# A change to a kernel

A Trainium2 kernel in raw Bass. Each change is traced through the code before it is run; then its result is given, and at the end why.

## The inputs

From the reference program:

~~~python
D_MODEL = 1024
BATCH = 1
SEQ = 256
DEPTH = 2
CHUNK = 64
N_A = DEPTH // 2
N_B = DEPTH - N_A
N_DENSE = (DEPTH + 1) // 2
N_MOE = DEPTH // 2
GMLP_CHUNK = 128
A_FFN = 6 * D_MODEL
A_HALF = A_FFN // 2
A_GROUPS = 8
A_GROUP_DIM = A_HALF // A_GROUPS
B_HEAD_DIM = 64
B_HEADS = D_MODEL // B_HEAD_DIM
Q_BLOCK = 128
D_FF = ((8 * D_MODEL // 3 + 255) // 256) * 256
N_EXPERTS = 8
TOP_K = 2
D_EXPERT = 7 * D_MODEL // 2
RMS_EPS = 1e-6
NEG_INF = -1e30
HEAD_DIM = 64
ROT_DIM = HEAD_DIM // 4
ROPE_THETA = 500000.0
DIL_GROUPS = ((128, 1), (512, 4), (2048, 16))
HEADS_PER_DIL_GROUP = 2
N_HEADS_A = len(DIL_GROUPS) * HEADS_PER_DIL_GROUP
N_HEADS_B = 6
N_HEADS_M = 4
MOBA_BLOCK = 256
MOBA_TOPK = 3
MOBA_Q_CHUNK = 32
N_MEM = 256
D_FF_2 = 4 * D_MODEL
N_BRANCH = 3
WIDTH_A = N_HEADS_A * HEAD_DIM
WIDTH_A_OUT = HEADS_PER_DIL_GROUP * HEAD_DIM
WIDTH_B = N_HEADS_B * HEAD_DIM
WIDTH_M = N_HEADS_M * HEAD_DIM
D_IN = 3 * WIDTH_A + 3 * WIDTH_B + WIDTH_M + N_BRANCH * D_MODEL
def setup_inputs(seed=0):
    out = dict(first_inputs(seed))
    for name, value in second_inputs(seed + 1).items():
        if name != "x":
            out[name + "_2"] = value
    return out
def setup_inputs(seed=0):
    import zlib
    import numpy as np
    out = dict(_drawn_inputs(seed))
    spreads = {}
    factors = {'a_v_norm_g': 3.173,
     'kv_norm_g': 8.0,
     'kv_b_f': 3.658,
     'k_norm_g': 3.925,
     'b_norm_g': 4.478,
     'q_norm_g': 8.0,
     'norm_mix_2': 3.945,
     'norm_mem_2': 8.0}
    for name, (base, spread) in spreads.items():
        noise = np.random.default_rng([zlib.crc32(name.encode()), seed]).standard_normal(out[name].shape)
        drawn = base * np.exp(spread * noise) if base else spread * noise
        out[name] = jnp.asarray(drawn.astype(out[name].dtype))
    for name, factor in factors.items():
        out[name] = (out[name] * factor).astype(out[name].dtype)
    return out
~~~

## The kernel

This version passes the check below. Parts that the changes do not touch are left out, as marked.

~~~python
from contextlib import ExitStack
import concourse.bass as bass
from concourse import mybir
F32 = mybir.dt.float32
F32R = mybir.dt.float32r
BF16 = mybir.dt.bfloat16
I32 = mybir.dt.int32
U32 = mybir.dt.uint32
ALU = mybir.AluOpType
ACT = mybir.ActivationFunctionType
AX = mybir.AxisListType
P = 128
S = 256
NT = S // P
D = 1024
KC = D // P
BANK = 512
EPS = 1e-6
DEPTH = 2
HD = 64
# ... lines 21 to 26 left out
HEADS = D // HD
N_EXP = 8
# ... lines 29 to 33 left out
W_A, W_B, W_M = 384, 384, 256
# ... lines 35 to 44 left out
C_ID, C_TRI, C_IOTA, C_ONES, C_COS = 0, 128, 256, 384, 640
# ... lines 46 to 50 left out
G_K, G_Q, G_BF, G_L = 48, 49, 50, 51
N_SML = G_L + DEPTH * 3 * KC
GATES = [0, 1, 4, 5, 2, 3]
QKVG = [("kv", 0), ("kv", 1), ("bi", 0), ("bi", 1), ("kv", 2), ("kv", 3), ("bi", 2), ("bi", 3)]
# ... lines 55 to 99 left out
T_NUM, T_BANK, T_PREV = {}, {}, {}
def number_fills():
    last = [None, None]
    for where, keys in (("first", T_FIRST), ("layer", T_LAYER)):
        if where == "layer":
            last = [None, None]
        for n, k in enumerate(keys):
            bank = k[-1] % 2
# ... lines 108 to 126 left out
def expert_units():
    keys = []
# ... lines 129 to 147 left out
def items_layer():
    out = []
    for t in range(NT):
        a = []
        for hh in range(H_A):
            tiles = []
            for g, (diag, off) in enumerate(((CAUSAL, NEAR), (D4, D4OFF), (D16, D16OFF))):
                head = 2 * g + hh
# ... lines 156 to 158 left out
             for h in range(H_B)]
        m = [(H_A + h, [(12 + h, 6 + h // 2, kt, ("m", h), None, None) for kt in range(NT)])
             for h in range(H_M)]
        if t == 0:
            out += [(t, a), (t, b)]
        else:
            out += [(t, a[0:1]), (t, a[1:2]), (t, b[0:3]), (t, b[3:6])]
# ... lines 166 to 173 stand in the diff
            w_layer, out):
    ctx = ExitStack()
    with ctx:
        def sb(name, shape, dt=F32):
            return ctx.enter_context(nc.sbuf_tensor(name, shape, dt))
        def sem(name):
            return ctx.enter_context(nc.semaphore(name))
        raw = sb("raw", [P, RING, UNIT])
# ... lines 182 to 185 left out
        x_hi = sb("x_hi", [P, KC, S], F32R)
        x_lo = sb("x_lo", [P, KC, S], F32R)
        t_hi = sb("t_hi", [P, KC, S], F32R)
        t_lo = sb("t_lo", [P, KC, S], F32R)
        gu = sb("gu", [P, NT, BANK])
        pr = sb("pr", [P, NT, BANK])
        arena = sb("arena", [P, 6 * NT * D])
        qz = sb("qz", [P, HEADS, S])
        kT = sb("kT", [P, KC, S])
        cst = sb("cst", [P, N_CST])
# ... lines 196 to 204 stand in the diff
        rs = sb("rs", [P, 2 * HEADS])
        rsn = sb("rsn", [P, len(LATE), NT])
        ssv = sb("ssv", [P, NT, NA])
        nmx = sb("nmx", [P, 2, 8])
        sums = sb("sums", [P, NT, HEADS])
        rsum = sb("rsum", [P, NT, HEADS])
        npass_i = sb("npass_i", [P, 1], I32)
        ident = cst[:, C_ID:C_ID + P]
# ... lines 213 to 215 left out
        ones = cst[:, C_ONES:C_ONES + P]
        ones2 = cst[:, C_ONES:C_ONES + S]
        mask_f = gu[:, :, :].rearrange("p t n -> p (t n)")[:, 0:N_MASK * P]
        def slab(n, width=NT * D, at=0):
            return arena[:, n * NT * D + at:n * NT * D + at + width]
        v_a = slab(0, NT * A_HALF).rearrange("p (t n) -> p t n", t=NT)
        gv_b = slab(3, A_HALF)
        wsT = slab(4, A_GROUPS * P, at=D).rearrange("p (g i) -> p g i", g=A_GROUPS)
        ws = slab(5, A_GROUPS * P).rearrange("p (g j) -> p g j", g=A_GROUPS)
        wsr = slab(5).rearrange("p (t g i) -> p t g i", t=NT, g=A_GROUPS)
        k_t = slab(0).rearrange("p (t n) -> p t n", t=NT)
        v_t = slab(1).rearrange("p (t n) -> p t n", t=NT)
# ... lines 228 to 238 stand in the diff
        dispg = slab(0, NT * SLOTS, at=D + 256).rearrange("p (t n) -> p t n", t=NT)
        comb = slab(0, S, at=D + 512)
        ye = slab(1, D)
        lg = slab(1, NT * 8, at=D).rearrange("p (t n) -> p t n", t=NT)
        mx8 = slab(1, NT * 8, at=D + 16).rearrange("p (t n) -> p t n", t=NT)
        mi8 = slab(1, NT * 8, at=D + 32).bitcast(U32).rearrange("p (t n) -> p t n", t=NT)
        mif = slab(1, NT * 8, at=D + 48).rearrange("p (t n) -> p t n", t=NT)
# ... lines 246 to 259 left out
        Y = ctx.enter_context(nc.psum_tensor("Y", [P, 4, BANK], F32))
        U = ctx.enter_context(nc.psum_tensor("U", [P, 2, BANK], F32))
        T = ctx.enter_context(nc.psum_tensor("T", [P, 2, BANK], F32))
# ... lines 263 to 266 left out
        def pair(n):
            return [U[:, t, :] for t in range(NT)] if n % 2 == 0 else [Y[:, t, :] for t in range(NT)]
        side = [Y[:, NT + t, :] for t in range(NT)]
# ... lines 270 to 279 left out
        s_rest = sem("s_rest")
# ... lines 281 to 284 left out
        s_wf = sem("s_wf")
        s_wr = sem("s_wr")
# ... lines 287 to 289 left out
        s_zero = sem("s_zero")
# ... lines 291 to 295 left out
        t_filled = sem("t_filled")
        t_split = sem("t_split")
        t_done = sem("t_done")
# ... lines 299 to 303 left out
        proj_out = sem("proj_out")
        hid_act = sem("hid_act")
        hid_ready = sem("hid_ready")
        v_ready = sem("v_ready")
        sp_v = sem("sp_v")
        sp_a = sem("sp_a")
        h_done = sem("h_done")
        v_step = sem("v_step")
        f_diag = sem("f_diag")
# ... lines 313 to 318 stand in the diff
        p_turned = sem("p_turned")
        pT_a = sem("pT_a")
        pT_v = sem("pT_v")
        pv_done = sem("pv_done")
        gate_tile0 = sem("gate_tile0")
        bi_tile0 = sem("bi_tile0")
        o0_turned = sem("o0_turned")
# ... lines 326 to 330 left out
        r_wr = sem("r_wr")
# ... lines 332 to 361 left out
        def filled(key, l=None):
            n = T_NUM[key] + 1
            return n if l is None else l * N_TL + n
# ... lines 365 to 367 left out
        def proj(key, l=None):
            n = PROJ[key] + 1
            return n if l is None else l * N_PL + n
# ... lines 371 to 376 left out
        def xr_no(key, l=None):
            n = XRS[key] + 1
            return n if l is None else l * 2 + n
        def rs_no(key, l=None):
            n = LATE[key] + 1
            return n if l is None else l * 3 + n
        def h_no(stage, t, l=None):
            n = H_STAGE[stage] * NT + t + 1
            return n if l is None else l * (2 * NT) + n
# ... lines 386 to 391 stand in the diff
            return rsn[:, LATE[key], t:t + 1]
        def sums_no(key, l=None):
            n = ["ad", "fd", "bo", "wo", "md"].index(key) + 1
            return n if l is None else l * 2 + n
        def item_no(i, l=None):
            return i + 1 if l is None else l * N_I2 + N_I1 + i + 1
        def pj_no(br, t, l):
# ... lines 399 to 409 left out
        def _(sp):
            sp.dma_start(ident, cst_d[:, C_ID:C_ID + P]).then_inc(s_const, 16)
            sp.dma_start(h[:, 0, :], x[0, 0:P, :]).then_inc(s_x[0], 16)
            sp.dma_start(sml[:, :], sml_d).then_inc(s_const, 16)
            for u in range(N_FIRST):
                if u == 1:
                    sp.dma_start(h[:, 1, :], x[0, P:S, :]).then_inc(s_x[1], 16)
# ... lines 417 to 442 left out
                sp.wait_ge(xr_ready, xr_no("M") + DEPTH * 2 + t + 1)
                sp.dma_start(out[0, t * P:(t + 1) * P, :], xr[:, t, :]).then_inc(s_out, 16)
            sp.wait_ge(s_out, NT * 16)
        @block.gpsimd
        def _(pool):
            pool.wait_ge(loaded[1], 16)
            pool.dma_start(gv_b, gv_d.partition_broadcast(P)).then_inc(s_gv, 16)
# ... lines 450 to 457 stand in the diff
            pool.wait_ge(o_done, o_no(1, DEPTH - 1))
            pool.dma_start(gfin, gfin_d.partition_broadcast(P)).then_inc(s_gfin, 16)
        @block.scalar
        def _(act):
            at = [0]
            def hi(u, l=None):
                s = unit_slot(u)
                n = LANDED[u]
                act.wait_ge(loaded[s], n if l is None else l * (N_LAYER // RING * 16) + n)
                if u >= RING:
                    n = u + 1 - RING
                    act.wait_ge(unit_used, n if l is None else l * N_LAYER + n)
                act.activation(w_hi[:, s, :], raw[:, s, :], ACT.Copy).then_inc(hi_ready, 1)
            def ahead(key, l=None):
                end = N_FIRST if l is None else N_FIRST + N_LAYER
                while at[0] < min(UNITS[key] + AHEAD + 1, end):
                    hi(at[0], l)
                    at[0] += 1
# ... lines 476 to 480 left out
            def split_rows(name, dest, gain, l=None, groups=4, start=0):
                for g in range(start, groups):
                    act.wait_ge(t_filled, filled((name, g), l))
# ... lines 484 to 487 left out
                    else:
                        for i in range(4):
                            last = act.activation(dest[:, k0 + i, tok], T[:, b, i * P:(i + 1) * P], ACT.Copy,
                                                  scale=gain[:, k0 + i:k0 + i + 1])
# ... lines 492 to 500 left out
            def evac(key, dest, func, banks, norm, l=None):
# ... lines 502 to 505 left out
                last.then_inc(proj_out, 1)
# ... lines 507 to 529 left out
            def split_hidden(key, chunks, l=None):
                buf = key[1] % 2
                for b in range(chunks // 2):
                    k = (*key, b) if chunks == 4 else key
                    act.wait_ge(t_filled, filled(k, l))
                    d = t_hi[:, 4 * buf + 2 * b:4 * buf + 2 * b + 2, :]
                    act.activation(d.rearrange("p k n -> p (k n)"), T[:, T_BANK[k], :], ACT.Copy).then_inc(t_split, 1)
            def split_o0(dest, chunks, l=None):
                act.wait_ge(o0_turned, 1 if l is None else l + 2)
                for g in range(2):
                    k = slice(4 * g, min(4 * g + 4, chunks))
                    n = k.stop - k.start
                    act.activation(dest[:, k, 0:P], Y[:, g, 0:n * P].rearrange("p (k n) -> p k n", k=n),
                                   ACT.Copy).then_inc(o0_hi, 1)
            def softmax(items, beside, l=None):
                beside(-1)
                for i in range(-1, len(items)):
# ... lines 547 to 554 left out
                    act.wait_ge(mx_ready, item_no(i + 1, l))
# ... lines 556 to 562 left out
            def pT_copy(i, l):
                act.wait_ge(p_turned, item_no(i, l))
                act.activation(pT_sb[:, 0:BANK], U[:, 0, :], ACT.Copy).then_inc(pT_a, 1)
# ... lines 566 to 577 left out
            def spatial():
                for j in range(1, NT * A_GROUPS, 2):
                    t, g = j // A_GROUPS, j % A_GROUPS
                    act.wait_ge(t_filled, filled(("sp", j)))
                    act.activation(v_a[:, t, g * A_GD:(g + 1) * A_GD], T[:, T_BANK["sp", j], 0:A_GD], ACT.Identity,
                                   bias=sml[:, G_BT + g:G_BT + g + 1]).then_inc(sp_a, 1)
# ... lines 584 to 589 left out
            root("KV", NT)
            def evac_part(key, banks):
                name, c = key
                dest = {"kv": (k_t, v_t), "bi": (q_t, gate_t)}[name][c // 2]
                evac(key, lambda t: dest[:, t, c % 2 * BANK:(c % 2 + 1) * BANK],
                     ACT.Sigmoid if name == "bi" and c >= 2 else ACT.Copy, banks, "KV")
            evac_part(QKVG[0], pair(0))
            split_rows("nB", t_hi, gains(G_B), groups=2)
# ... lines 598 to 618 stand in the diff
                                   scale=late("KV", 0)).then_inc(gate_tile0, 1)
                if AHEAD1[i + 1]:
                    ahead(AHEAD1[i + 1])
            softmax(ITEMS1, beside1)
            ahead(("bi", 3, 1))
            act.wait_ge(unit_used, used(("bi", 3, 1)))
            act.activation(gate_t[:, 1, BANK:2 * BANK], side[1], ACT.Sigmoid, scale=late("KV", 1)).then_inc(proj_out, 1)
            split_rows("oT", x_hi, None, start=2)
# ... lines 627 to 629 left out
            act.activation(gw[:, :, 1:2], gw[:, :, 0:1], ACT.Exp).then_inc(r_exp, 1)
            act.wait_ge(unit_used, N_FIRST)
            act.sem_inc(e_used, RING)
            def gather_hi(e, b, n):
                act.wait_ge(e_gath, n)
                act.activation(x_hi[:, 4 * b:4 * b + 4, tokens(e)], Y[:, 3 - b, :].rearrange("p (k n) -> p k n", k=4),
                               ACT.Copy).then_inc(e_ghi, 1)
# ... lines 637 to 641 left out
            with act.Fori(0, npass) as ps:
# ... lines 643 to 647 left out
                def e_hi_next():
# ... lines 649 to 652 left out
                    act.activation(w_hi[:, s, :], e_raw(k), ACT.Copy).then_inc(e_hi, 1)
# ... lines 654 to 663 left out
                for g in range(N_STEP):
# ... lines 665 to 677 left out
                    act.activation(t_hi[:, 4 * (g % 2):4 * (g % 2) + 4, 0:SLOTS],
                                   T[:, g % 2, :].rearrange("p (k n) -> p k n", k=4), ACT.Copy).then_inc(e_thi, 1)
# ... lines 680 to 687 left out
            for l in range(DEPTH):
# ... lines 689 to 709 left out
                def ahead_gate(b):
                    key, hf = gate_unit(b)
# ... lines 712 to 738 left out
        def _(dve):
            at = [0]
            steps = [0]
            def order(ins):
                steps[0] += 1
                ins.then_inc(v_step, 1)
                dve.wait_ge(v_step, steps[0])
# ... lines 746 to 749 left out
            def ahead(key, l=None):
                end = N_FIRST if l is None else N_FIRST + N_LAYER
                while at[0] < min(UNITS[key] + AHEAD + 1, end):
                    lo(at[0], l)
                    at[0] += 1
# ... lines 755 to 797 left out
            def gated(key, other, l=None):
                if key != ("au", 0):
                    ahead((*key, 1), l)
                if key[1] > 0:
                    before = (key[0], key[1] - 1)
# ... lines 803 to 822 left out
            def split_hidden(key, chunks, l=None):
                buf = key[1] % 2
                for b in range(chunks // 2):
# ... lines 826 to 828 left out
                    dve.tensor_tensor(t_lo[:, sl, :].rearrange("p k n -> p (k n)"), T[:, T_BANK[k], :],
                                      t_hi[:, sl, :].rearrange("p k n -> p (k n)").bitcast(F32),
                                      ALU.subtract).then_inc(t_done, 1)
# ... lines 832 to 848 left out
            def softmax(items, beside, finish, l=None):
                for i in range(-1, len(items)):
                    if i >= 0:
                        n = sum(len(o[1]) for o in items[i][1]) * P
                        dve.wait_ge(p_turned, item_no(i, l))
                        dve.tensor_copy(pT_sb[:, BANK:n], U[:, 1, 0:n - BANK]).then_inc(pT_v, 1)
                    if i + 1 < len(items):
                        outs = items[i + 1][1]
                        w = len(outs[0][1]) * P
                        dve.wait_ge(l_filled, item_no(i + 1, l))
# ... lines 859 to 864 left out
                    if i >= 0 and (i + 1 == len(items) or items[i + 1][0] != items[i][0]):
                        dve.wait_ge(pv_done, item_no(i, l))
# ... lines 867 to 883 left out
            for c in range(NA):
                ahead(("av", c, 1))
                if c == 3:
                    for i in range(2):
                        dve.wait_ge(t_filled, filled(("wsT", i)))
                        dve.tensor_copy(wsT[:, 4 * i:4 * i + 4, :].rearrange("p g n -> p (g n)"),
                                        T[:, T_BANK["wsT", i], :]).then_inc(t_done, 1)
                    dve.wait_ge(t_done, filled(("wsT", 1)))
                    dve.memset(wsT[HD:P, :, 0:HD], 0.0)
                dve.wait_ge(proj_out, proj(("av", c)))
# ... lines 894 to 904 left out
            dve.tensor_copy(identb[:, :], ident).then_inc(s_bf, 1)
            dve.tensor_copy(maskb[:, :, :].rearrange("p m n -> p (m n)"), mask_f).then_inc(s_bf, 1)
            dve.wait_ge(s_bf, 2)
            dve.wait_ge(s_rest, 16)
            order(dve.tensor_reduce(ss[:, :], ssv[:, :, :], AX.X, ALU.add))
            dve.tensor_scalar(var[:, 0:NT], ss[:, :], 1.0 / A_HALF, EPS, ALU.mult, ALU.add).then_inc(n_var, 1)
            inverse(NT, "V")
            for t in range(NT):
                dve.tensor_scalar(wsr[:, t, :, :].rearrange("p g i -> p (g i)"), wsT[:, :, :].rearrange("p g i -> p (g i)"),
                                  rs[:, t:t + 1], None, ALU.mult).then_inc(v_ready, 1)
            ahead(("au", 0, 1))
            for j in range(0, NT * A_GROUPS, 2):
                t, g = j // A_GROUPS, j % A_GROUPS
                dve.wait_ge(t_filled, filled(("sp", j)))
                dve.tensor_scalar(v_a[:, t, g * A_GD:(g + 1) * A_GD], T[:, T_BANK["sp", j], 0:A_GD],
                                  sml[:, G_BT + g:G_BT + g + 1], None, ALU.add).then_inc(sp_v, 1)
            dve.wait_ge(sp_v, A_GROUPS * NT // 2)
            dve.wait_ge(sp_a, A_GROUPS * NT // 2)
            dve.sem_inc(t_done, NT * A_GROUPS)
# ... lines 924 to 926 left out
            row_scale(h, "F")
            dve.wait_ge(rs_ready, rs_no("F"))
            mlp("fu", "fd", NF, 2, 1, None)
            add_and_split(("fd", NF - 2), ("fd", NF - 1), ("kv", 0, 0), "nKV", gains(G_KV))
            after_h("F")
            row_scale(h, "KV")
            dve.wait_ge(rs_ready, rs_no("KV"))
# ... lines 934 to 944 stand in the diff
                    last = dve.tensor_reduce(var[:, t * HEADS:(t + 1) * HEADS],
                                             sq_t[:, t, :].rearrange("p (o d) -> p o d", d=HD), AX.X, ALU.add)
                order(last)
                dve.tensor_scalar(var[:, :], var[:, :], 1.0 / HD, EPS, ALU.mult, ALU.add).then_inc(n_var, 1)
                ahead(after)
                inverse(2 * HEADS, key)
                for t in range(NT):
                    r3 = rows[:, t, :].rearrange("p (o d) -> p o d", d=HD)
                    last = dve.tensor_tensor(r3, r3, rs[:, t * HEADS:(t + 1) * HEADS].unsqueeze(2).to_broadcast([P, HEADS, HD]),
                                             ALU.mult)
                last.then_inc(v_ready, 1)
            ahead(("kv", 0, 1))
            split_rows("nB", t_hi, t_lo, gains(G_B), groups=2)
# ... lines 958 to 969 stand in the diff
            dve.wait_ge(t_done, filled(("fT", 0)))
# ... lines 971 to 996 stand in the diff
            def finish1(t):
                over_sums(t, HEADS).then_inc(o_done, 1)
            def beside1(i):
                if AHEAD1[i + 1]:
                    ahead(AHEAD1[i + 1])
                if i == N_I1 - 2:
                    dve.wait_ge(o_done, o_no(0))
                    dve.wait_ge(proj_out, proj(("bi", 2)))
# ... lines 1005 to 1008 left out
            dve.wait_ge(proj_out, proj(("bi", 3)))
# ... lines 1010 to 1032 left out
            dve.tensor_tensor(gw[:, :, 0:1], mx8[:, :, 1:2], mx8[:, :, 0:1], ALU.subtract).then_inc(r_diff, 1)
# ... lines 1034 to 1066 left out
            def gather_lo(e, b, n):
                dve.wait_ge(e_ghi, n)
                dve.tensor_tensor(x_lo[:, 4 * b:4 * b + 4, tokens(e)], Y[:, 3 - b, :].rearrange("p (k n) -> p k n", k=4),
                                  x_hi[:, 4 * b:4 * b + 4, tokens(e)].bitcast(F32), ALU.subtract).then_inc(e_glo, 1)
# ... lines 1071 to 1075 left out
            with dve.Fori(0, npass) as ps:
# ... lines 1077 to 1083 left out
                def e_lo_next():
# ... lines 1085 to 1087 left out
                    dve.tensor_tensor(w_lo[:, s, :], e_raw(k), w_hi[:, s, :].bitcast(F32), ALU.subtract).then_inc(e_lo, 1)
# ... lines 1089 to 1096 left out
                for g in range(N_STEP):
# ... lines 1098 to 1100 left out
                    dve.tensor_tensor(pr[:, 0, :], gu[:, 0, :], U[:, 1, :], ALU.mult).then_inc(e_hid, 1)
# ... lines 1102 to 1105 left out
                    dve.tensor_tensor(t_lo[:, sl, 0:SLOTS], T[:, g % 2, :].rearrange("p (k n) -> p k n", k=4),
                                      t_hi[:, sl, 0:SLOTS].bitcast(F32), ALU.subtract).then_inc(e_tlo, 1)
# ... lines 1108 to 1110 left out
                    if s == 3:
                        dve.wait_ge(e_turn, n0 + (e + 1))
                        dve.tensor_copy(comb, Y[:, 2, 0:S]).then_inc(e_comb, 1)
# ... lines 1114 to 1120 left out
            for l in range(DEPTH):
# ... lines 1122 to 1127 left out
                if l == 0:
                    dve.wait_ge(e_scat, npass * (N_EXP * E_SCAT) + E_SCAT // 2)
# ... lines 1130 to 1132 left out
                if l == 0:
                    dve.wait_ge(e_scat, npass * (N_EXP * E_SCAT) + E_SCAT)
# ... lines 1135 to 1148 left out
                dve.wait_ge(proj_out, proj(("in", NQ - 1), l))
                for t in range(NT):
# ... lines 1151 to 1157 left out
                        last = dve.tensor_tensor(rot[:, f], a, b, ALU.mult)
                    order(last)
                    dve.tensor_tensor(x1, rot[:, 0], rot[:, 1], ALU.subtract)
                    last = dve.tensor_tensor(x2, rot[:, 2], rot[:, 3], ALU.add)
                    if t == 0:
                        order(last)
                last.then_inc(v_ready, 1)
                def ahead_gate(b):
# ... lines 1166 to 1171 stand in the diff
                        r = slice(half * HD, (half + 1) * HD)
                        last = dve.tensor_scalar(qz[r, 4 * g + half:4 * g + 4:2, :],
                                                 T[r, T_BANK["qT2", g], :].rearrange("p (k n) -> p k n", k=2),
                                                 HD ** -0.5, None, ALU.mult)
                    last.then_inc(t_done, 1)
                ahead_gate(1)
                for g in range(4):
                    dve.wait_ge(t_filled, filled(("kT2", g), l))
                    dve.tensor_copy(kT[:, 2 * g:2 * g + 2, :].rearrange("p k n -> p (k n)"),
                                    T[:, T_BANK["kT2", g], :]).then_inc(t_done, 1)
# ... lines 1182 to 1185 left out
                for g, n in ((2, 4), (3, 2)):
                    dve.wait_ge(t_split, split(("oT2", g), l))
                    k = slice(4 * (g - 2), 4 * (g - 2) + n)
                    dve.tensor_tensor(t_lo[:, k, P:S], T[:, g % 2, 0:n * P].rearrange("p (k n) -> p k n", k=n),
                                      t_hi[:, k, P:S].bitcast(F32), ALU.subtract).then_inc(t_done, 1)
# ... lines 1191 to 1208 left out
                dve.wait_ge(proj_out, proj(("in", NQ + GATES[-1]), l))
# ... lines 1210 to 1228 left out
            for t in range(NT):
# ... lines 1230 to 1236 left out
                dve.tensor_scalar(var[:, one], ss[:, one], 1.0 / D, EPS, ALU.mult, ALU.add).then_inc(n_var, 1)
# ... lines 1238 to 1241 left out
                dve.scalar_tensor_tensor(xr[:, t, :], h[:, t, :], rs[:, one], gfin, ALU.mult, ALU.mult).then_inc(xr_ready, 1)
        @block.tensor
        def _(pe):
# ... lines 1245 to 1248 left out
            def up_unit(key, hf, banks, a_hi, a_lo, l=None):
                pe.wait_ge(lo_ready, used((*key, hf), l))
                for t in range(NT):
                    last = up_tile(key, hf, t, banks, a_hi, a_lo)
                last.then_inc(unit_used, 1)
            def up_moved(key, banks, name, rows, ready, l=None):
                for t, hf in ((0, 0), (0, 1), (1, 0), (1, 1)):
# ... lines 1256 to 1258 left out
                    pe.wait_ge(lo_ready, used((*key, hf), l))
                    pe.wait_ge(t_done, filled((name, 2 * t + hf), l))
# ... lines 1261 to 1268 left out
            def up_tile(key, hf, t, banks, a_hi, a_lo):
                s = unit_slot(UNITS[(*key, hf)])
                for q in range(4):
                    kc = 4 * hf + q
# ... lines 1273 to 1280 left out
            def beside_unit(key, hf, first, a_hi, a_lo, l=None):
                if hf == 0 and not first:
                    pe.wait_ge(proj_out, proj(key, l) - 1)
                up_unit(key, hf, side, a_hi, a_lo, l)
# ... lines 1285 to 1320 left out
            def out_moved(key, turned, rows, ready, between, l=None, beside_first=False):
                part = lambda i: (x_hi[:, 2 * i:2 * i + 2, :], x_lo[:, 2 * i:2 * i + 2, :])
                for t, i in ((0, 0), (0, 1), (1, 0), (1, 1)):
# ... lines 1324 to 1328 left out
                    if t == 1 or not beside_first:
                        pe.wait_ge(t_done, filled((turned, 2 * t), l))
# ... lines 1331 to 1333 left out
                pe.wait_ge(t_done, filled((turned, 3), l))
                down_last_two([(key, 2), (key, 3)], [part(2), part(3)], between, l)
            def fill(key, l=None):
                prev = T_PREV[key]
                if prev is not None:
                    pe.wait_ge(t_done, filled(prev, l))
                return T[:, T_BANK[key], :]
            def turn_rows(name, rows, l=None, groups=4, start=0):
                for g in range(start, groups):
                    bank = fill((name, g), l)
# ... lines 1344 to 1347 left out
                    last.then_inc(t_filled, 1)
            def turn_hidden(key, chunks, l=None):
                pe.wait_ge(hid_ready, hid(key, l))
                for b in range(chunks // 2):
                    k = (*key, b) if chunks == 4 else key
                    bank = fill(k, l)
# ... lines 1354 to 1357 left out
                    last.then_inc(t_filled, 1)
            def project(key, n, a_hi, a_lo, l=None):
                if n >= 2:
                    pe.wait_ge(proj_out, proj(key, l) - 2)
                up(key, pair(n), a_hi, a_lo, l)
            def mlp(name, dname, n_chunks, chunks, per, between, l=None, moved=None):
                def downs(c, units):
                    last_fill = (name, c, chunks // 2 - 1) if chunks == 4 else (name, c)
                    pe.wait_ge(t_done, filled(last_fill, l))
# ... lines 1367 to 1389 left out
                pe.wait_ge(t_done, filled((name, c, 1) if chunks == 4 else (name, c), l))
# ... lines 1391 to 1393 left out
            def spatial():
                for j in range(NT * A_GROUPS):
                    t, g = j // A_GROUPS, j % A_GROUPS
                    pe.wait_ge(v_ready, t + 1)
                    if j < 2:
                        bank = fill(("sp", j))
                    else:
                        pe.wait_ge((sp_v, sp_a)[j % 2], j // 2)
                        bank = T[:, T_BANK["sp", j], :]
                    pe.matmul(bank[:, 0:A_GD], wsr[:, t, g, :], v_a[:, t, g * A_GD:(g + 1) * A_GD], start=True, stop=True)\
                        .then_inc(t_filled, 1)
            def turn_o0(chunks, l=None):
                pe.wait_ge(*((xr_ready, xr_no("O0")) if l is None else (o_done, o_no(0, l))))
# ... lines 1407 to 1409 left out
            def softmax(items, value, beside, l=None):
                def logits(i):
                    if i >= 1:
                        pe.wait_ge(p_ready, item_no(i - 1, l))
                    c = 0
                    for o, tiles in items[i][1]:
                        for head, kp, kt, v, mask, forget in tiles:
# ... lines 1417 to 1425 stand in the diff
                    last.then_inc(l_filled, 1)
                logits(0)
                beside(-1)
                for i in range(len(items)):
                    t, outs = items[i]
                    pe.wait_ge(p_ready, item_no(i, l))
                    n = sum(len(tiles) for _, tiles in outs)
# ... lines 1433 to 1440 left out
                    pe.wait_ge(pT_a, item_no(i, l))
                    pe.wait_ge(pT_v, item_no(i, l))
# ... lines 1443 to 1460 left out
            for c in range(NA):
# ... lines 1462 to 1465 left out
                if c == 2:
                    pe.wait_ge(s_wsp, 16)
                    for i in range(2):
                        bank = fill(("wsT", i))
                        for q in range(4):
                            last = pe.transpose(bank[:, q * P:(q + 1) * P], ws[:, 4 * i + q, :], ident)
                        last.then_inc(t_filled, 1)
# ... lines 1473 to 1522 stand in the diff
                    u, t = n // NT, n % NT
                    beside_half(("bi", 2 + u // 2), u % 2, t, t_hi, t_lo, signal=bi_tile0 if n == 6 else None)
            softmax(ITEMS1, lambda tile: v_t[:, tile[2], tile[3][1] * HD:(tile[3][1] + 1) * HD], beside1)
            pe.wait_ge(o0_done, o0_no())
            o_tile = lambda t: pe.wait_ge(xr_ready, xr_no("O"))
            out_moved("bo", "oT", xr, o_tile, lambda: turn_first("nM", h, h_tile("B")), beside_first=True)
            pe.wait_ge(r_wr, 1)
            for t in range(NT):
# ... lines 1531 to 1533 left out
                pe.wait_ge(t_done, filled(("nM", 2 * t + 1)))
# ... lines 1535 to 1544 left out
            pe.matmul(U[:, 0, 32:32 + N_EXP], ones, chosen[:, 1, :], start=False, stop=True).then_inc(r_place, 1)
            pe.wait_ge(xr_ready, xr_no("M"))
            def gather(b, disp_no):
                pe.wait_ge(e_disp, disp_no)
                for q in range(4):
                    kc = 4 * b + q
# ... lines 1551 to 1559 left out
            with pe.Fori(0, npass) as ps:
# ... lines 1561 to 1568 left out
                def e_up(g):
# ... lines 1570 to 1574 left out
                    for j in range(4):
# ... lines 1576 to 1578 left out
                        for q in range(4):
                            kc = 4 * (j % 2) + q
# ... lines 1581 to 1636 left out
            for l in range(DEPTH):
# ... lines 1638 to 1649 left out
                def gates(b):
                    key, hf = gate_unit(b)
                    beside_unit(key, hf, b == 0, x_hi, x_lo, l)
                def gates_half(n):
                    key, hf = gate_unit(n // NT)
# ... lines 1655 to 1664 left out
                for name, cols in (("qT2", q_at), ("kT2", k_at)):
                    for g in range(4):
                        bank = fill((name, g), l)
                        for i in range(2):
                            rows, c = cols[2 * g + i]
# ... lines 1670 to 1674 left out
                def value(tile):
                    which, head = tile[3]
                    rows, c = {"a": (qkv, a0 + 2 * W_A), "b": (qkv, b0 + 2 * W_B), "m": (km, W_M)}[which]
# ... lines 1678 to 1681 left out
                for g, n in ((2, 4), (3, 2)):
                    bank = fill(("oT2", g), l)
# ... lines 1684 to 1739 left out
def laid_out(np, a):
    def cols(w, width=BANK):
        return w.reshape(2, 4, P, -1, width).transpose(3, 0, 2, 1, 4).reshape(-1, 2, P, 4 * width)
    def rows(w):
# ... lines 1744 to 1761 left out
    for l in range(DEPTH):
        proj = np.concatenate([a["w_proj_a_2"][l], a["w_proj_m_2"][l], a["w_proj_b_2"][l]], axis=0)
# ... lines 1764 to 1768 left out
def kernel(**inputs):
# ... lines 1770 to 1774 left out
    sml = np.zeros((P, N_SML), f32)
# ... lines 1776 to 1778 left out
    sml[:, G_K] = np.tile(a["k_norm_g"], 2)
    sml[:, G_Q] = np.tile(a["q_norm_g"][0], 2)
# ... lines 1781 to 1799 left out
~~~

## The check

Each version is built for the chip and then run in the instruction-level simulator with its race detector on. The run must end, and the outputs must be finite and agree with the reference within bounds. A version can fail by a data race, a semaphore race, a deadlock, NaN or inf, wrong values, a read of memory that it has not written, or a refusal by the build. The simulator fills memory that was never written with NaN and refuses most reads of bytes that still belong to an earlier tile.

## Change 1, to the kernel above

~~~diff
--- before.py
+++ after.py
@@ -166,8 +166,8 @@
         out.append((t, m))
     return out
 ITEMS1, ITEMS2 = items_first(), items_layer()
-BESIDE1 = [[0], [1], [2], [3], [4, 6], [5], [7]]
-AHEAD1 = [("bi", 2, 0), ("bi", 2, 0), ("bi", 2, 1), ("bi", 2, 1), ("bi", 3, 0), None, None]
+BESIDE1 = [[0, 1], [2], [3], [4], [6], [5], [7]]
+AHEAD1 = [("bi", 2, 0), ("bi", 2, 1), ("bi", 2, 1), ("bi", 2, 1), ("bi", 3, 0), None, None]
 BESIDE2 = [[6, 7], [8, 9], [10, 11], [12, 13], [14, 15], [16, 17], [18, 19], [20], [21]]
 N_I1, N_I2 = len(ITEMS1), len(ITEMS2)
 def program(nc, x, mem, cst_d, masks_d, sml_d, gv_d, gm_d, gfin_d, a_w_spatial, kv_f, m_w_router, w_first, w_expert,
@@ -196,9 +196,8 @@
         sml = sb("sml", [P, N_SML])
         identb = sb("identb", [P, P], BF16)
         maskb = sb("maskb", [P, N_MASK, P], BF16)
-        wf = sb("wf", [P, KC, HEADS])
-        wr = sb("wr", [P, KC, N_EXP])
-        wr2 = sb("wr2", [P, KC, 2 * N_EXP], F32R)
+        wf2 = sb("wf2", [P, KC, 2 * HEADS], F32R)
+        wr2 = wf2[:, :, 0:2 * N_EXP]
         ss = sb("ss", [P, NT])
         var = sb("var", [P, 2 * HEADS])
         sd = sb("sd", [P, 2 * HEADS])
@@ -228,11 +227,11 @@
         q_t = slab(2).rearrange("p (t n) -> p t n", t=NT)
         gate_t = slab(3).rearrange("p (t n) -> p t n", t=NT)
         sq_t = slab(4).rearrange("p (t n) -> p t n", t=NT)
-        sel = slab(5).rearrange("p (h j) -> p h j", h=HEADS)
-        fz = sq_t[:, 0, 0:S]
-        fa = sq_t[:, 0, S:2 * S]
-        fe = sq_t[:, 0, 2 * S:3 * S]
-        ncum = sq_t[:, 1, 0:S]
+        k_more = slab(5).rearrange("p (h n) -> p h n", h=KC)
+        fz, fa, fe, ncum = [qz[:, i, :] for i in range(4)]
+        wf = kT[:, 0, 0:KC * HEADS].rearrange("p (k n) -> p k n", k=KC)
+        wr = kT[:, 1, 0:KC * N_EXP].rearrange("p (k n) -> p k n", k=KC)
+        gq = slab(3, 1)
         diag = pr[:, :, 0:P]
         gm_b = slab(0, D)
         disp = slab(0, NT * SLOTS, at=D).rearrange("p (t n) -> p t n", t=NT)
@@ -313,6 +312,9 @@
         f_z = sem("f_z")
         f_e = sem("f_e")
         ncum_ready = sem("ncum_ready")
+        s_ncum = sem("s_ncum")
+        f_wf = sem("f_wf")
+        odd_done = sem("odd_done")
         l_filled = sem("l_filled")
         mx_ready = sem("mx_ready")
         p_ready = sem("p_ready")
@@ -386,6 +388,17 @@
         def layer_gain(l, j):
             at = G_L + (l * 3 + j) * KC
             return sml[:, at:at + KC]
+        def keys_of(head):
+            return kT[:, head, :] if head < KC else k_more[:, head - KC, :]
+        def four_keys(g, half):
+            part = kT if g < 2 else k_more
+            return part[0:HD, 4 * (g % 2) + half:4 * (g % 2) + 4:2, :]
+        def four_queries(g, half):
+            return qz[0:HD, 4 * g + half:4 * g + 4:2, :]
+        def turned_heads(name, g, half):
+            return T[half * HD:(half + 1) * HD, T_BANK[name, g], :].rearrange("p (k n) -> p k n", k=2)
+        def odd_no(name, g):
+            return (0 if name == "kT" else 4) + g + 1
         def token_tile(g):
             return g // 2, 4 * (g % 2), slice(g // 2 * P, (g // 2 + 1) * P)
         def late(key, t):
@@ -450,8 +463,13 @@
             pool.dma_start(ws, a_w_spatial[0].rearrange("g i j -> i g j")).then_inc(s_wsp, 16)
             pool.dma_start(mask_f, masks_d).then_inc(s_mask, 16)
             pool.dma_start(cst[:, P:N_CST], cst_d[:, P:N_CST]).then_inc(s_rest, 16)
-            pool.dma_start(wf[:, :, :], kv_f.rearrange("(kc p) n -> p kc n", p=P)).then_inc(s_wf, 16)
-            pool.dma_start(wr[:, :, :], m_w_router[0].rearrange("(kc p) n -> p kc n", p=P)).then_inc(s_wr, 16)
+            pool.dma_start(wf, kv_f.rearrange("(kc p) n -> p kc n", p=P)).then_inc(s_wf, 16)
+            pool.dma_start(wr, m_w_router[0].rearrange("(kc p) n -> p kc n", p=P)).then_inc(s_wr, 16)
+            pool.memset(qz[HD:HD + 1, :, :], 1.0).then_inc(s_zero, 1)
+            pool.wait_ge(ncum_ready, 1)
+            pool.dma_start(kT[HD:HD + 1, :, :], ncum[0:KC, :]).then_inc(s_ncum, 16)
+            pool.dma_start(k_more[HD:HD + 1, :, :], ncum[KC:HEADS, :]).then_inc(s_ncum, 16)
+            pool.wait_ge(l_filled, item_no(N_I1 - 1))
             pool.memset(qz[:, :, :], 0.0).then_inc(s_zero, 1)
             pool.wait_ge(xr_ready, xr_no("O"))
             pool.dma_start(gm_b, gm_d.partition_broadcast(P)).then_inc(s_gm, 16)
@@ -598,21 +616,35 @@
             ahead(("kv", 1, 0))
             split_rows("nB", t_hi, gains(G_B), start=2)
             evac_part(QKVG[1], pair(1))
+            act.wait_ge(f_z, 1)
+            act.activation(fe[0:HEADS, :], fa[0:HEADS, :], ACT.Exp).then_inc(f_e, 1)
             ahead(("bi", 0, 0))
+            act.wait_ge(f_z, 2)
+            act.activation(fe[0:HEADS, :], fa[0:HEADS, :], ACT.Ln).then_inc(f_e, 1)
             root("K", 2 * HEADS)
-            for n in range(2, 4):
-                evac_part(QKVG[n], pair(n))
+            evac_part(QKVG[2], pair(2))
+            def odd_heads(name, dest, g, gain):
+                act.wait_ge(t_filled, filled((name, g)))
+                act.activation(dest(g, 1), turned_heads(name, g, 1), ACT.Copy, scale=gain[HD:P, :]).then_inc(odd_done, 1)
+            g_k = sml[:, G_K:G_K + 1]
+            ahead(("bi", 1, 0))
+            for g in range(2):
+                odd_heads("kT", four_keys, g, g_k)
+            evac_part(QKVG[3], pair(3))
+            for g in range(2, 4):
+                odd_heads("kT", four_keys, g, g_k)
             ahead(("kv", 2, 0))
             root("Q", 2 * HEADS)
-            ahead(("kv", 2, 1))
-            act.wait_ge(f_z, 1)
-            act.activation(fe[0:HEADS, :], fa[0:HEADS, :], ACT.Exp).then_inc(f_e, 1)
             evac_part(("kv", 2), side)
-            act.wait_ge(f_z, 2)
-            act.activation(fe[0:HEADS, :], fa[0:HEADS, :], ACT.Ln).then_inc(f_e, 1)
+            act.wait_ge(s_ncum, 32)
+            for g in range(2):
+                odd_heads("qT", four_queries, g, gq)
+            ahead(("kv", 3, 0))
+            for g in range(2, 4):
+                odd_heads("qT", four_queries, g, gq)
             def beside1(i):
-                if i in (-1, 3):
-                    evac_part(QKVG[{-1: 5, 3: 6}[i]], side)
+                if i in (-1, 2):
+                    evac_part(*{-1: (QKVG[5], pair(0)), 2: (QKVG[6], side)}[i])
                 if i == 4:
                     act.wait_ge(bi_tile0, 1)
                     act.activation(gate_t[:, 0, BANK:2 * BANK], side[0], ACT.Sigmoid,
@@ -934,11 +966,11 @@
             for t in range(NT):
                 last = dve.tensor_scalar(diag[:, t, :], ident, late("KV", t), None, ALU.mult)
             last.then_inc(f_diag, 1)
-            dve.tensor_copy(sel, ident[:, 0:HEADS].unsqueeze(2).to_broadcast([P, HEADS, P]))
-            dve.wait_ge(s_wr, 16)
-            order(dve.tensor_copy(wr2[:, :, 0:N_EXP], wr[:, :, :]))
-            dve.tensor_tensor(wr2[:, :, N_EXP:2 * N_EXP], wr[:, :, :], wr2[:, :, 0:N_EXP].bitcast(F32),
-                              ALU.subtract).then_inc(r_wr, 1)
+            dve.tensor_scalar(gq[:, :], sml[:, G_Q:G_Q + 1], HD ** -0.5, None, ALU.mult)
+            dve.wait_ge(s_wf, 16)
+            order(dve.tensor_copy(wf2[:, :, 0:HEADS], wf))
+            dve.tensor_tensor(wf2[:, :, HEADS:2 * HEADS], wf, wf2[:, :, 0:HEADS].bitcast(F32),
+                              ALU.subtract).then_inc(f_wf, 1)
             def head_norm(rows, key, after):
                 for t in range(NT):
                     order(dve.tensor_tensor(sq_t[:, t, :], rows[:, t, :], rows[:, t, :], ALU.mult))
@@ -958,12 +990,6 @@
             ahead(("kv", 1, 0))
             split_rows("nB", t_hi, t_lo, gains(G_B), start=2)
             ahead(("kv", 1, 1))
-            dve.wait_ge(proj_out, proj(("kv", 1)))
-            head_norm(k_t, "K", ("bi", 0, 0))
-            ahead(("bi", 1, 1))
-            dve.wait_ge(proj_out, proj(("bi", 1)))
-            head_norm(q_t, "Q", ("kv", 2, 0))
-            order(dve.memset(sq_t[:, :, :], 0.0))
             dve.wait_ge(t_filled, filled(("fT", 0)))
             order(dve.tensor_copy(fe[0:HEADS, :], T[0:HEADS, 0, S:2 * S]))
             dve.tensor_tensor(fz[0:HEADS, :], T[0:HEADS, 0, 0:S], fe[0:HEADS, :], ALU.mult).then_inc(t_done, 1)
@@ -971,26 +997,36 @@
             order(dve.tensor_scalar(fz[0:HEADS, :], fz[0:HEADS, :], sml[0:HEADS, G_BF:G_BF + 1], None, ALU.add))
             order(dve.tensor_scalar(fe[0:HEADS, :], fz[0:HEADS, :], -1.0, None, ALU.mult))
             dve.tensor_tensor(fa[0:HEADS, :], fe[0:HEADS, :], fz[0:HEADS, :], ALU.min).then_inc(f_z, 1)
-            ahead(("kv", 2, 1))
+            dve.wait_ge(s_wr, 16)
+            order(dve.tensor_copy(wr2[:, :, 0:N_EXP], wr))
+            dve.tensor_tensor(wr2[:, :, N_EXP:2 * N_EXP], wr, wr2[:, :, 0:N_EXP].bitcast(F32),
+                              ALU.subtract).then_inc(r_wr, 1)
             dve.wait_ge(f_e, 1)
             dve.tensor_scalar(fa[0:HEADS, :], fe[0:HEADS, :], 1.0, None, ALU.add).then_inc(f_z, 1)
-            for g in range(4):
-                dve.wait_ge(t_filled, filled(("kT", g)))
-                dve.tensor_scalar(kT[:, 2 * g:2 * g + 2, :].rearrange("p k n -> p (k n)"), T[:, T_BANK["kT", g], :],
-                                  sml[:, G_K:G_K + 1], None, ALU.mult).then_inc(t_done, 1)
+            dve.wait_ge(proj_out, proj(("kv", 1)))
+            head_norm(k_t, "K", ("bi", 0, 0))
             dve.wait_ge(f_e, 2)
             order(dve.scalar_tensor_tensor(fa[0:HEADS, :], fz[0:HEADS, :], 0.0, fe[0:HEADS, :], ALU.min, ALU.subtract))
             dve.tensor_tensor_scan(ncum[0:HEADS, :], ones2[0:HEADS, :], fa[0:HEADS, :], 0.0, ALU.mult, ALU.subtract).then_inc(ncum_ready, 1)
+            def even_heads(name, dest, g, gain):
+                dve.wait_ge(t_filled, filled((name, g)))
+                dve.tensor_scalar(dest(g, 0), turned_heads(name, g, 0), gain[0:HD, :], None, ALU.mult).then_inc(t_done, 1)
+            g_k = sml[:, G_K:G_K + 1]
+            ahead(("bi", 1, 0))
+            for g in range(2):
+                even_heads("kT", four_keys, g, g_k)
+            ahead(("bi", 1, 1))
+            for g in range(2, 4):
+                even_heads("kT", four_keys, g, g_k)
+            dve.wait_ge(proj_out, proj(("bi", 1)))
+            head_norm(q_t, "Q", ("kv", 2, 0))
+            ahead(("kv", 2, 1))
+            dve.wait_ge(s_ncum, 32)
+            for g in range(2):
+                even_heads("qT", four_queries, g, gq)
             ahead(("kv", 3, 0))
-            dve.wait_ge(s_zero, 1)
-            for g in range(4):
-                dve.wait_ge(t_filled, filled(("qT", g)))
-                for half in range(2):
-                    r = slice(half * HD, (half + 1) * HD)
-                    last = dve.tensor_scalar(qz[r, 4 * g + half:4 * g + 4:2, :],
-                                             T[r, T_BANK["qT", g], :].rearrange("p (k n) -> p k n", k=2),
-                                             sml[r, G_Q:G_Q + 1], HD ** -0.5, ALU.mult, ALU.mult)
-                last.then_inc(t_done, 1)
+            for g in range(2, 4):
+                even_heads("qT", four_queries, g, gq)
             ahead(("kv", 3, 1))
             def output_gate(t):
                 dve.tensor_tensor(xr[:, t, :], xr[:, t, :], gate_t[:, t, :], ALU.mult).then_inc(xr_ready, 1)
@@ -1166,6 +1202,7 @@
                     key, hf = gate_unit(b)
                     ahead((*key, hf), l)
                 ahead_gate(0)
+                dve.wait_ge(s_zero, 2)
                 for g in range(4):
                     dve.wait_ge(t_filled, filled(("qT2", g), l))
                     for half in range(2):
@@ -1417,9 +1454,11 @@
                             dst = logit_bank[:, c:c + P]
                             q = qz[:, head, items[i][0] * P:(items[i][0] + 1) * P]
                             keys = slice(kt * P, (kt + 1) * P)
-                            last = pe.matmul(dst, q, kT[:, kp, keys], start=True, stop=forget is None and mask is None)
-                            if forget is not None:
-                                last = pe.matmul(dst, sel[:, forget, :], ncum[:, keys], start=False, stop=mask is None)
+                            if forget is None:
+                                last = pe.matmul(dst, q, kT[:, kp, keys], start=True, stop=mask is None)
+                            else:
+                                r = slice(0, HD + 1)
+                                last = pe.matmul(dst, q[r, :], keys_of(forget)[r, keys], start=True, stop=mask is None)
                             if mask is not None:
                                 last = pe.matmul(dst, identb[:, :], maskb[:, mask, :], start=False, stop=True)
                             c += P
@@ -1473,50 +1512,61 @@
             pe.wait_ge(proj_out, proj(("av", NA - 1)))
             mlp("au", "ad", NA, 4, 2, lambda: turn_first("nF", h, h_tile("A")))
             mlp("fu", "fd", NF, 2, 1, lambda: turn_first("nKV", h, h_tile("F")), moved=("nF", h, h_tile("A")))
+            def forget_rows():
+                pe.wait_ge(f_wf, 1)
+                bank = fill(("fT", 0))
+                for kc in range(KC):
+                    w_f = [wf2[:, kc, n * HEADS:(n + 1) * HEADS] for n in range(2)]
+                    for n, (w, part) in enumerate(((w_f[0], x_hi), (w_f[0], x_lo), (w_f[1], x_hi))):
+                        last = pe.matmul(bank[0:HEADS, 0:S], w, part[:, kc, :],
+                                         start=n == 0 and kc == 0, stop=n == 2 and kc == KC - 1)
+                pe.wait_ge(f_diag, 1)
+                pe.wait_ge(s_rest, 16)
+                for t in range(NT):
+                    last = pe.matmul(bank[0:HEADS, S + t * P:S + (t + 1) * P], ones[:, 0:HEADS], diag[:, t, :], start=True, stop=True)
+                last.then_inc(t_filled, 1)
+            def turn_heads(name, rows, groups):
+                for g in groups:
+                    before = odd_no(name, g) - 2
+                    if before > 0:
+                        pe.wait_ge(odd_done, before)
+                    bank = fill((name, g))
+                    for i in range(2):
+                        for t in range(NT):
+                            c = (2 * g + i) * P
+                            last = pe.transpose(bank[:, i * S + t * P:i * S + (t + 1) * P], rows[:, t, c:c + P], ident)
+                    last.then_inc(t_filled, 1)
             for n in range(4):
                 if n == 0:
                     up_moved(QKVG[0], pair(0), "nKV", h, h_tile("F"))
                 else:
                     if n == 2:
                         pe.wait_ge(t_done, filled(("nB", 3)))
+                        forget_rows()
                     if n >= 2:
                         pe.wait_ge(proj_out, proj(QKVG[n]) - 2)
                     for hf in range(2):
                         up_unit(QKVG[n], hf, pair(n), *((x_hi, x_lo) if QKVG[n][0] == "kv" else (t_hi, t_lo)))
                         if n == 1 and hf == 0:
                             turn_rows("nB", h, start=2)
+                        if n == 3 and hf == 0:
+                            pe.wait_ge(v_ready, NT + 1)
+                            turn_heads("kT", k_t, range(2))
                 if n == 0:
                     turn_rows("nB", h, groups=2)
-            pe.wait_ge(s_wf, 16)
-            bank = fill(("fT", 0))
-            for n, part in enumerate((x_hi, x_lo)):
-                for kc in range(KC):
-                    last = pe.matmul(bank[0:HEADS, 0:S], wf[:, kc, :], part[:, kc, :].bitcast(F32),
-                                     start=n == 0 and kc == 0, stop=n == 1 and kc == KC - 1)
-            pe.wait_ge(f_diag, 1)
-            pe.wait_ge(s_rest, 16)
-            for t in range(NT):
-                last = pe.matmul(bank[0:HEADS, S + t * P:S + (t + 1) * P], ones[:, 0:HEADS], diag[:, t, :], start=True, stop=True)
-            last.then_inc(t_filled, 1)
-            def turn_heads(name, rows):
-                for g in range(4):
-                    bank = fill((name, g))
-                    for i in range(2):
-                        for t in range(NT):
-                            c = (2 * g + i) * P
-                            last = pe.transpose(bank[:, i * S + t * P:i * S + (t + 1) * P], rows[:, t, c:c + P], ident)
-                    last.then_inc(t_filled, 1)
+            turn_heads("kT", k_t, range(2, 4))
             for hf in range(2):
                 beside_unit(("kv", 2), hf, True, x_hi, x_lo)
-            pe.wait_ge(v_ready, NT + 1)
-            turn_heads("kT", k_t)
-            beside_unit(("kv", 3), 0, False, x_hi, x_lo)
             pe.wait_ge(v_ready, NT + 2)
-            turn_heads("qT", q_t)
-            beside_unit(("kv", 3), 1, False, x_hi, x_lo)
+            turn_heads("qT", q_t, range(2))
+            pe.wait_ge(proj_out, proj(("bi", 1)))
+            up_unit(("kv", 3), 0, pair(0), x_hi, x_lo)
+            turn_heads("qT", q_t, range(2, 4))
+            up_unit(("kv", 3), 1, pair(0), x_hi, x_lo)
             pe.wait_ge(t_done, filled(("qT", 3)))
-            pe.wait_ge(proj_out, proj(("bi", 1)))
-            pe.wait_ge(ncum_ready, 1)
+            pe.wait_ge(odd_done, odd_no("qT", 3))
+            pe.wait_ge(s_ncum, 32)
+            pe.wait_ge(s_zero, 1)
             pe.wait_ge(s_bf, 2)
             def beside1(i):
                 for n in BESIDE1[i + 1]:
~~~

### Trace

1. Hunks in order.
- BESIDE1/AHEAD1: retimes the eight half units of ("bi",2) and ("bi",3).
- SBUF: wf, wr, wr2 replaced by wf2 [P,8,32] F32R, with wr2 = wf2[:,:,0:16].
- Views: fz, fa, fe, ncum move to qz heads 0..3; wf/wr to kT slices 0/1; k_more takes slab 5; gq is column 0 of slab 3.
- Semaphores s_ncum, f_wf, odd_done; helpers for 64-row heads.
- Pool: ones at qz row 64, two DMAs of ncum into row 64 of the keys, a later clear of qz.
- ACT: Exp/Ln earlier, odd heads, kv3 taken from pair(0), ("bi",2) evacuated at i=2.
- DVE: gq, the wf split, a new order of the forget chain and head norms, even heads; s_zero 2 in the layer.
- PE: one 65-row logit matmul, forget_rows, turn_heads in pairs, kv3 into U.

2. Beside schedule. Halves 0,1 (bi2 hf0) run at i=-1, 2 at 0, 3 at 1, 4 (bi3 hf0 t0) at 2, 6 at 3, 5 at 4, 7 at 5: all eight once. ACT evacuates bi2 at i=2, one step after half 3, the same spacing as before (half 3 at 2, evacuation at 3). bi_tile0 is signalled by n==6 at i=3 and awaited by ACT at i=4. Half 4 at i=2 needs the low part of (bi,3,0), while AHEAD1 names it at i=3; `ahead(("bi",2,1))` goes AHEAD units further, so AHEAD of at least 1 covers it. The constant is left out.

3. Space: removed 512+256+512 = 1280 bytes per partition, added 8*32*4 = 1024. The total falls.

4. wf/wr inside kT. Pool DMAs fill kT[:,0,0:128] and kT[:,1,0:64]; DVE waits s_wf 16 and s_wr 16 before its reads. Could keys overwrite them early? DVE reads wf before f_wf and wr before `head_norm(k_t...)`. ACT's first odd write needs t_filled of ("kT",0), which PE gives only after v_ready NT+1, later in DVE's order. The row-64 DMA waits ncum_ready, later still. Closed.

5. wr2 over wf2. DVE writes wr2 after `dve.wait_ge(t_filled, filled(("fT", 0)))`, and that increment is on the last forget_rows matmul. The Trainium skill's TensorE page says matmuls complete in program order, so wf2 has been read. PE waits f_wf 1 before reading it, and both operands are F32R.

6. gq. Written by DVE in slab 3, where gv_b is dead. Is it clobbered by gate_t[:,0,0]? That write is bi2's evacuation at ACT i=2. ACT's own gq reads are covered by PE's wait on odd_done 8, DVE's by PE's wait on t_done of ("qT",3), both before softmax units.

7. Forget vector in qz. fz, fa, fe, ncum occupy rows 0..15 of heads 0..3; the ones row is 64, disjoint. Queries rewrite rows 0..63 of those heads: both DVE and ACT first wait s_ncum 32, the sum of two 16s, after ncum_ready 1 from the scan. So every use of fa, fe and ncum is past. The Exp/Ln handshake is f_z 1, f_e 1, f_z 2, f_e 2, in order on each side.

8. Head indices. Chunk 2g+i, half h is head 4g+2i+h. g=0,h=1 writes kT heads 1,3; g=2,h=0 writes k_more 0,2, read as heads 8,10; g=3,h=1 writes k_more 5,7, heads 13,15. Slab 5 holds 2048 = 8*256 words. Queries use the same 4g+half step. Row 64 gives 1.0*ncum[key], the old second product.

9. Rows 65..127 of qz and k_more are unwritten at that point. `q[r, :]` and `keys_of(forget)[r, keys]` with r = 0:65 never reach them. Row 64 is covered by PE waits s_zero 1 and s_ncum 32, the rest by t_done and odd_done 8. The forget entry of the first items lies in omitted lines; the forgetting code already used it as the head row.

10. T banks. DVE reads partitions 0..63 while ACT reads 64..127 of one bank: is it a collision? The Trainium skill's PSUM page says different quadrants of one bank may be accessed together. Refill: kT2 waits odd_done 1, kT3 2, qT0 3, qT3 6, each the previous odd reader of that bank; `fill` covers DVE through t_done. ACT moving rows 64..127 to 0..63 keeps aligned starts, and scale gain[HD:P] shares the input's rows.

11. Deadlock at the forget chain. DVE does `ahead(("kv",1,1))` before fT, needing a high part one unit beyond ACT's `ahead(("kv",1,0))`; ACT then evacuates kv1 and waits f_z 1 before `ahead(("bi",0,0))`. Is that unit stuck behind f_z? It depends on evac's omitted lines. The unrolled evacuation of bi3 prints `ahead(("bi", 3, 1))` before its unit_used wait, so the same form in evac would supply it. Nothing printed establishes a cycle.

12. Middle units. PE runs forget_rows, bi0, bi1 hf0, kT0..1, bi1 hf1, kT2..3. DVE after ncum runs ahead(bi,1,0), even 0..1, ahead(bi,1,1), even 2..3; ACT matches with odd 0..1, evacuation of bi1, odd 2..3. PE's wait for v_ready NT+1 needs head_norm K, which needs ACT's root K after f_z 2, which DVE gives before the norm. The q half goes the same way around kv3. No cycle among these.

13. kv3 in U. PE waits proj_out for bi1, so bi0's evacuation of U is past. Softmax reuses U for turned probabilities: is kv3 still there? ACT runs beside(-1), which evacuates kv3, before its loop waits mx_ready 1. If p_ready comes from the exponent there (line omitted), strict FIFO puts it after the evacuation, and PE waits p_ready before turning.

14. qz clear. Pool waits l_filled of the last first-block item, so every logit read of qz has ended; DVE waits s_zero 2 before layer queries. PE's s_zero 1 can only be met by the first memset, since the second follows logits PE issues after that wait.

15. DMA shape: ncum[0:8,:] into kT[64:65,8,256]; both hold 2048 words, and each side takes its partitions from dim 0. Whether the builder wants equal shapes is not stated by the Trainium skill.

16. Weighing: the riskiest new access is the ncum row DMA into the keys with queries later overwriting its source; `wait_ge(s_ncum, 32)` on DVE, ACT and PE closes it. The residual doubts are the lookahead inside evac and the DMA shape. No fault follows from the printed lines, so the forecast is a pass.

Verdict before the run: it passes the check (chance of passing: 77 in 100).

### Result

The version passed the check. It also gave the right result on a Trainium2 chip.

## Why change 1 passed

A near version failed with a data race:

~~~text
RaceCondition: Single-core race (core 0)
WRITE(qz) without proper synchronization with prior op READ(qz) that updates s_ncum to 16, but this WRITE only waited on s_ncum >= 0. The prior op is SDMA packets on SWDGE queue 0 (qPoolDynamic) engines 0,1,2,3,4,5,6,7 (#6 on engine 0).
Prior Instruction I-1875 :  PL DMACopy wait:S[ncum_ready]>=1 out=[dt.float32@kT_set+131072:[[2048, 1], [256, 8], [1, 256]]] in=[dt.float32@qz_set+768:[[4096, 8], [1, 1], [1, 256]]] queue=qPoolDynamic mode=Copy oob_is_err=True cce_op=AluOpType.bypass single_packet=False ant_dge_precooked=False  update:S[s_ncum]+=16
[cut]
~~~

From that version to this one:

~~~diff
--- before.py
+++ after.py
@@ -637,4 +637,5 @@
             root("Q", 2 * HEADS)
             evac_part(("kv", 2), side)
+            act.wait_ge(s_ncum, 32)
             for g in range(2):
                 odd_heads("qT", four_queries, g, gq)
@@ -1566,4 +1567,5 @@
             pe.wait_ge(odd_done, odd_no("qT", 3))
             pe.wait_ge(s_ncum, 32)
+            pe.wait_ge(s_zero, 1)
             pe.wait_ge(s_bf, 2)
             def beside1(i):
~~~

The change parks the forget scan in the query buffer: `fz, fa, fe, ncum = [qz[:, i, :] for i in range(4)]`, so `ncum` is head 3 of `qz`, rows 0 to 15. Two Pool DMAs copy it into row 64 of the keys, and later the query heads overwrite it.

ACT is the engine most exposed. `odd_heads("qT", four_queries, 0, gq)` writes rows 0 to 63 of heads 1 and 3. Its own wait, `filled((name, g))`, leads back to `v_ready` from `head_norm(q_t, ...)`, which DVE issues before its own `dve.wait_ge(s_ncum, 32)`. So neither that chain nor DVE's wait orders ACT behind the DMAs. `act.wait_ge(s_ncum, 32)` does: 32 needs both increments of 16.

The near version lacked that line. It also lacked `pe.wait_ge(s_zero, 1)`, which orders PE behind the row of ones and is not what this message reports. The message says a WRITE(qz) "only waited on s_ncum >= 0" after a DMA reading `qz_set+768` over 8 partitions; 768 is 3*256, head 3, and `kT_set+131072` is 64*2048, row 64. The message does not print the writing instruction; ACT's odd-head write is likely, since DVE's even heads of g=0 touch heads 0 and 2 and carry their own wait.

The rule, that an engine may overwrite a DMA source only when it is properly synchronized with the DMA that reads it, comes from the message.

The trace in hindsight. The forecast was right. Step 7 decided it: it places the forget vectors in heads 0 to 3 and has "both DVE and ACT first wait s_ncum 32". Step 16 names the same access and line.

Step 9 is false in one detail, without effect: rows 65 to 127 of `k_more` are not unwritten, since slab 5 held `ws` and then `wsr` on all 128 partitions. They hold old values, and reads of rows 0 to 64 never reach them.

The pass settles step 11's doubt about the lookahead inside `evac`, which rested on left-out lines and a guess by analogy, and step 2's `AHEAD` constant. It also settles step 15's: the near message already prints the DMA built with `[[2048, 1], [256, 8], [1, 256]]` against `[[4096, 8], [1, 1], [1, 256]]`, 2048 words each. Step 13 leaned on an unseen `p_ready` line, and step 6 on `gv_b` being dead.

To carry over. When scratch that a DMA still reads is moved into a buffer that two engines later fill, check that each of those engines has its own ordering behind the full DMA count, since a wait on one does not cover the other.
